# A change to a kernel

A Trainium2 kernel in raw Bass. Each change is traced through the code before it is run; then its result is given, and at the end why.

## The inputs

From the reference program:

~~~python
D_MODEL = 1024
BATCH = 1
SEQ = 512
DEPTH = 1
HEAD_DIM = 64
NSA_HEADS = 8
NSA_KV_GROUPS = 2
FOX_HEADS = 8
ROT_DIM = HEAD_DIM // 4
ROPE_THETA = 500000.0
CMP_BLOCK = 32
CMP_STRIDE = 16
SEL_BLOCK = 64
N_SEL = 8
WINDOW = 512
Q_BLOCK = 128
N_EXPERTS = 32
TOP_K = 4
D_FF = D_MODEL
SWIGLU_ALPHA = 1.702
SWIGLU_LIMIT = 7.0
MOE_BLOCK = 128
NORM_EPS = 1e-6
NEG = -1e30
FORCE_BONUS = 1e4
NSA_Q = NSA_HEADS * HEAD_DIM
NSA_KV = NSA_KV_GROUPS * HEAD_DIM
NSA_GATE = NSA_HEADS * 3
FOX_W = FOX_HEADS * HEAD_DIM
IN_SIZES = [NSA_Q, NSA_KV, NSA_KV, NSA_KV, NSA_KV, NSA_KV, NSA_KV, NSA_GATE, FOX_W, FOX_W, FOX_W, FOX_HEADS, D_MODEL, D_MODEL]
IN_COLS = sum(IN_SIZES)
IN_SPLITS = [int(v) for v in np.cumsum(IN_SIZES)[:-1]]
kernel_name = 'hybrid_nsa_fox_moe_block'
_drawn_inputs = setup_inputs
def setup_inputs(seed: int = 0) -> dict:
    key = jax.random.key(seed)
    ks = jax.random.split(key, 20)
    L, D, E, F = DEPTH, D_MODEL, N_EXPERTS, D_FF
    nrm = lambda k, shape: jax.random.normal(k, shape, jnp.float32)
    return {
        'x': nrm(ks[0], (BATCH, SEQ, D)),
        'positions': jax.random.randint(ks[1], (BATCH, 1), 0, 1024, jnp.int32) + jnp.arange(SEQ, dtype=jnp.int32)[None, :],
        'norm1_g': 1.0 + 0.02 * nrm(ks[2], (L, D)),
        'w_in': nrm(ks[3], (L, D, IN_COLS)) * D ** -0.5,
        'cmp_pos_emb': 0.1 * nrm(ks[4], (L, 2, CMP_BLOCK, HEAD_DIM)),
        'cmp_w1': nrm(ks[5], (L, 2, CMP_BLOCK * HEAD_DIM, HEAD_DIM)) * (CMP_BLOCK * HEAD_DIM) ** -0.5,
        'cmp_w2': nrm(ks[6], (L, 2, HEAD_DIM, HEAD_DIM)) * HEAD_DIM ** -0.5,
        'fox_f_bias': 2.0 + 0.5 * nrm(ks[7], (L, FOX_HEADS)),
        'w_proj_nsa': nrm(ks[8], (L, NSA_Q, D)) * NSA_Q ** -0.5,
        'w_proj_fox': nrm(ks[9], (L, FOX_W, D)) * FOX_W ** -0.5,
        'w_out': nrm(ks[10], (L, D, D)) * D ** -0.5,
        'norm2_g': 1.0 + 0.02 * nrm(ks[11], (L, D)),
        'router_w': nrm(ks[12], (L, D, E)) * D ** -0.5,
        'router_b': 0.01 * nrm(ks[13], (L, E)),
        'expert_w1': nrm(ks[14], (L, E, D, 2 * F)) * D ** -0.5,
        'expert_b1': 0.01 * nrm(ks[15], (L, E, 2 * F)),
        'expert_w2': nrm(ks[16], (L, E, F, D)) * F ** -0.5,
        'expert_b2': 0.01 * nrm(ks[17], (L, E, D)),
        'norm_f_g': 1.0 + 0.02 * nrm(ks[18], (D,)),
    }
def setup_inputs(seed=0):
    import zlib
    import numpy as np
    out = dict(_drawn_inputs(seed))
    spreads = {}
    factors = {'expert_b1': 8.0, 'expert_b2': 8.0, 'norm_f_g': 2.908}
    for name, (base, spread) in spreads.items():
        noise = np.random.default_rng([zlib.crc32(name.encode()), seed]).standard_normal(out[name].shape)
        drawn = base * np.exp(spread * noise) if base else spread * noise
        out[name] = __import__('jax').numpy.asarray(drawn.astype(out[name].dtype))
    for name, factor in factors.items():
        out[name] = (out[name] * factor).astype(out[name].dtype)
    return out
~~~

## The kernel

This version passes the check below. Parts that the changes do not touch are left out, as marked.

~~~python
from contextlib import ExitStack
import numpy as np
import concourse.bass as bass
from concourse import mybir
F32 = mybir.dt.float32
BF16 = mybir.dt.bfloat16
F16 = mybir.dt.float16
I32 = mybir.dt.int32
ALU = mybir.AluOpType
ACT = mybir.ActivationFunctionType
AX = mybir.AxisListType
P = 128
S = 512
D = 1024
NT = S // P
NK = D // P
# ... lines 17 to 23 left out
E = 32
TOPK = 4
F = D
TG = 32
NG = 3
CAP = NG * TG
MAX_EXTRA = (TOPK * S - 1) // (CAP + 1)
# ... lines 31 to 34 left out
HOT_PARTS = ((0, 4), (4, 16), (16, E))
# ... lines 36 to 52 left out
class Steps:
    def __init__(self, eng, sem):
        self.eng, self.sem, self.n, self.turn = eng, sem, 0, 0
    def link(self, ins):
        ins.then_inc(self.sem, 1)
        self.n += 1
        self.eng.wait_ge(self.sem, self.turn + self.n)
    def enter(self, i, per):
        self.turn, self.first, self.per = i * per, self.n, per
    def leave(self, turns):
        assert self.n - self.first == self.per, (self.n - self.first, self.per)
        self.turn, self.n = 0, self.first + turns * self.per
# ... lines 65 to 91 left out
def hybrid_block(nc, x, positions, norm1_g, w_in, cmp_pos_emb, cmp_w1, cmp_w2, fox_f_bias, w_proj_nsa,
                 w_proj_fox, w_out, norm2_g, router_w, router_b, expert_w1, expert_b1, expert_w2,
                 expert_b2, norm_f_g, rope_freqs, out):
    with ExitStack() as ctx:
        def sb(name, shape, dt=F32):
            return ctx.enter_context(nc.sbuf_tensor(name, shape, dt))
        def sem(name):
            return ctx.enter_context(nc.semaphore(name))
# ... lines 100 to 170 left out
        ps = ctx.enter_context(nc.psum_tensor("ps", [P, 8, 512], F32))
        o_bank = ps[:, O_BANK, :]
        def work(b):
            return ps[:, b, :]
        def scores(h, t):
            bank, at = {3: (0, 0), 2: (1, 0), 0: (1, 384), 1: (2, 0)}[t]
            return ps[:, 3 * h + bank, at:at + P * (t + 1)]
# ... lines 178 to 190 left out
        dve_step = sem("dve_step")
# ... lines 192 to 231 left out
        x2_d = nc.dram_tensor("x2", (S + 1 + CAP, D), F32, kind="Internal").ap()
# ... lines 233 to 248 left out
        one_hot = qk_f[:, 0:E * CAP // 2].bitcast(F16).rearrange("p (e s) -> p e s", e=E)
# ... lines 250 to 254 left out
        value = v_sel[:, :, :].rearrange("p a b -> p (a b)")[:, NK * E:2 * NK * E].bitcast(F16).rearrange(
            "p (t e v) -> p t e v", t=NT, v=4)
        no_value = rt[3][:, 3].rearrange("p t e -> p (t e)")[:, 0:2 * E].bitcast(F16)
        slot_no = rt[3][:, 2].rearrange("p t e -> p (t e)")[:, 0:CAP]
        r_bias, one_e = (rt[3][:, 0, n, :] for n in range(2))
        cum, many, one_row, count = (rt[3][:, 1, n, :] for n in range(4))
        earlier, ones = (v_win[:, n, :].bitcast(F16)[:, 0:P] for n in range(2))
# ... lines 262 to 264 left out
        now_gate, pad_of = small2[:, 48:50], small2[0:CAP, 50:51]
# ... lines 266 to 274 left out
        row_of, row_pad = v_fox[0:CAP, 0, 0:2 * E].rearrange("p (v e) -> p v e", v=2), v_fox[0:CAP, 0, 2 * E:3 * E]
        gate_y = v_fox[:, 1, 0:2 * E].rearrange("p (n e) -> p n e", n=2)
        split = v_fox[0:CAP, 2, :].rearrange("p (e v) -> p e v", v=4)
        zero_sb = hT_f[0:CAP, 3 * D:4 * D]
        ov = [mix_f[:, 1024 * n:1024 * n + NX * E].rearrange("p (o e) -> p o e", o=NX) for n in range(2)]
        ov_o, ov_e, ov_s = (cmp_neg[:, :, :, :].rearrange("p a b c -> p (a b c)")[:, NX * n:NX * n + NX] for n in range(3))
        def halves(v):
            return [v[:, 1024 * n:1024 * n + 1024] for n in range(v.shape[1] // 1024)]
        oTn_f = oT_nsa[:, :, :].rearrange("p a s -> p (a s)")
        oTf_f = oT_fox[:, :, :].rearrange("p a s -> p (a s)")
        xg = halves(oTn_f)
        xT = [v[:, 0:NK * CAP].rearrange("p (c m) -> p c m", c=NK) for v in halves(oTf_f)]
        gT = [v[:, 0:2 * NG * P].rearrange("p (g m) -> p g m", g=2 * NG) for v in halves(hT_f[:, 0:2048])]
        yb = [v[:, 0:768] for v in halves(hT_f[:, 2048:4096])]
        gt_b, up_b, sg_b, act_b = (v[:, 0:NG * 256].rearrange("p (g n) -> p g n", g=NG) for v in halves(mix_f))
        y_in = [ring[:, 2 * t:2 * t + 2, :].rearrange("p a b -> p (a b)").rearrange("p (k d) -> p k d", k=TOPK)
                for t in range(NT)]
        gf_b = xs[:, 0, :]
        hc_g, hc_u = ps[:, 0:NG, 0:256], ps[:, 0:NG, 256:512]
        y_ps = ps[:, 4:6, :].rearrange("p a b -> p (a b)")[:, 0:768]
        x2_half = x2_d.rearrange("a (h d) -> (a h) d", h=2)
        x2_quarter = x2_d.rearrange("a (h d) -> (a h) d", h=4)
        def turned_x2(u, c, end):
            return ps[:, 5 if u == 2 * NT - 1 and c >= 2 else u, c * P:end * P]
        def routed(t, n):
# ... lines 300 to 305 stand in the diff
        w_mix_loaded = [sem("w_mix_loaded%d" % b) for b in range(2)]
        w_o_loaded = sem("w_o_loaded")
        b_loaded = sem("b_loaded")
        router_loaded = sem("router_loaded")
        mix_full = sem("mix_full")
        mix_sig = sem("mix_sig")
        mix_free = sem("mix_free")
        mix_used = sem("mix_used")
        out_full = sem("out_full")
        x2_ready = sem("x2_ready")
        rs2_ready = sem("rs2_ready")
        x2T_full = sem("x2T_full")
        x2T_ready = sem("x2T_ready")
        w_r_ready = sem("w_r_ready")
        logits_full = sem("logits_full")
        chosen_ready = sem("chosen_ready")
        shifted = sem("shifted")
        expd_ready = sem("expd_ready")
        gates_ready = sem("gates_ready")
        x2_stored = sem("x2_stored")
        pos_full = sem("pos_full")
# ... lines 327 to 332 stand in the diff
        consts2 = sem("consts2")
        table_stored = sem("table_stored")
        idx_ready = sem("idx_ready")
        slab_loaded = [sem("slab_loaded%d" % b) for b in range(12)]
        w1_used = sem("w1_used")
        w2_used = sem("w2_used")
        now_ready = sem("now_ready")
        xg_loaded = [sem("xg_loaded%d" % b) for b in range(2)]
        xT_full = sem("xT_full")
        xT_ready = sem("xT_ready")
        gt_ready = sem("gt_ready")
        hc_free = sem("hc_free")
        sg_ready = sem("sg_ready")
        act_ready = sem("act_ready")
        gT_full = sem("gT_full")
        gT_ready = sem("gT_ready")
        y_ready = sem("y_ready")
        y_stored = [sem("y_stored%d" % b) for b in range(2)]
        extra_ready = sem("extra_ready")
        ov_hot = sem("ov_hot")
        ov_now = sem("ov_now")
        ov_w = sem("ov_w")
        ov_xg = sem("ov_xg")
        ov_pe = sem("ov_pe")
# ... lines 357 to 372 left out
        def _(sp):
# ... lines 374 to 479 left out
            def load_slab(e, c):
                if c < NK:
                    src = expert_w1[0].rearrange("e (c p) n -> e p c n", p=P)
                    src = src[bass.ds(e, 1), :, c, :] if not isinstance(e, int) else src[e:e + 1, :, c, :]
                    src = src.rearrange("e p n -> (e p) n")
                    dst = ring[:, c, :]
                else:
                    src = expert_w2[0].rearrange("e (s k p) n -> e p s k n", p=P, k=2)
                    src = src[bass.ds(e, 1), :, c - NK, :, :] if not isinstance(e, int) else src[e:e + 1, :, c - NK, :, :]
                    src = src.rearrange("e p k n -> (e p) k n")
                    dst = ring[:, c, :].rearrange("p (k n) -> p k n", k=2)
                sp.dma_start(dst, src).then_inc(slab_loaded[c], 16)
# ... lines 492 to 514 left out
            def load_w1(e):
                for c in range(NK):
                    sp.wait_ge(w1_used, NK * (e - 1) + c + 1)
# ... lines 518 to 531 left out
            with sp.Fori(0, MAX_EXTRA) as o:
                with sp.If(total > o):
# ... lines 534 to 536 left out
                    sp.sem_inc(sp_took, 1)
# ... lines 538 to 545 left out
                    sp.sem_inc(sp_took, 1)
# ... lines 547 to 555 left out
        def _(pool):
            step = Steps(pool, pool_step)
            def take(semaphore, value):
                pool.wait_ge(semaphore, value)
                pool.sem_inc(pool_took, 1)
# ... lines 561 to 612 left out
            step.link(pool.iota(value[:, :, :, 0], pattern=[[P, NT], [0, E]], base=1, channel_multiplier=1,
                                allow_small_or_imprecise_dtypes=True))
            step.link(pool.memset(minus_half, -0.5))
            step.link(pool.memset(no_value, 0.0))
            step.link(pool.iota(pad_of, pattern=[[0, 1]], base=S + 1, channel_multiplier=1,
                                allow_small_or_imprecise_dtypes=True))
            pool.iota(slot_no, pattern=[[1, CAP]], base=-int(UNPLACED), channel_multiplier=0,
# ... lines 620 to 635 left out
            pool.wait_ge(idx_ready, 1)
            pool.wait_ge(table_stored, 16 * (NT + 1))
            for b in range(2):
                pool.indirect_dma_start(out=xg[b][0:CAP, :], out_offset=None, in_=table_d,
                                        in_offset=bass.IndirectOffsetOnAxis(ap=idx_x[0:CAP, b:b + 1], axis=0))\
                    .then_inc(xg_loaded[b], 16)
            def now_gather(e, b):
                col = idx_x[:, e:e + 1] if isinstance(e, int) else idx_x[:, bass.ds(e, 1)]
                pool.tensor_copy(now_x[b][0:CAP, :], col[0:CAP, :]).then_inc(now_ready, 1)
            def gathered(b):
                pool.indirect_dma_start(out=xg[b][0:CAP, :], out_offset=None, in_=table_d,
                                        in_offset=bass.IndirectOffsetOnAxis(ap=now_x[b][0:CAP, :], axis=0))\
                    .then_inc(xg_loaded[b], 16)
            def now_scatter(e, b):
                for cols, now in ((idx_half, now_half), (idx_quarter, now_quarter)):
                    col = cols[:, e:e + 1] if isinstance(e, int) else cols[:, bass.ds(e, 1)]
                    pool.tensor_copy(now[b], col).then_inc(now_y_ready, 1)
            def scattered(b, count):
                pool.indirect_dma_start(out=x2_half, out_offset=bass.IndirectOffsetOnAxis(ap=now_half[b], axis=0),
                                        in_=yb[b][:, 0:512], in_offset=None, compute_op=ALU.add).then_inc(y_stored[b], 16)
                pool.indirect_dma_start(out=x2_quarter, out_offset=bass.IndirectOffsetOnAxis(ap=now_quarter[b], axis=0),
                                        in_=yb[b][:, 512:768], in_offset=None, compute_op=ALU.add).then_inc(y_stored[b], 16)
                pool.wait_ge(y_stored[b], 32 * count)
            def picked(to, e, b, signal):
                row = pick[:, e, :] if isinstance(e, int) else pick[:, bass.ds(e, 1), :].rearrange("p a m -> p (a m)")
                pool.tensor_copy(to[:, b, :], row).then_inc(signal, 1)
# ... lines 662 to 668 stand in the diff
                if more:
                    now_gather(e + 2, b)
                    take(now_ready, e + 1)
                    gathered(b)
                picked(pick_up, e + 1, o, pick_up_ready)
                if not (isinstance(count, int) and count == 0):
                    take(y_ready, e)
                    picked(pick_down, e + 1, o, pick_down_ready)
                    now_scatter(e - 1, o)
                    take(now_y_ready, 2 * e)
# ... lines 679 to 684 stand in the diff
            block(E - 3, 1, True, E // 2 - 1)
            block(E - 2, 0, False, E // 2 - 1)
            take(y_ready, E - 1)
            now_scatter(E - 2, 0)
            take(now_y_ready, 2 * E - 2)
            scattered(0, E // 2)
            take(y_ready, E)
            now_scatter(E - 1, 1)
            take(now_y_ready, 2 * E)
            scattered(1, E // 2)
            pool.wait_ge(extra_ready, 1)
            total = pool.value_load(extra[0:1, NX:NX + 1], min_val=0, max_val=MAX_EXTRA)
            pool.sem_inc(ov_over, 1)
            with pool.Fori(0, MAX_EXTRA) as o:
                with pool.If(total > o):
                    for b in range(2):
                        pool.wait_ge(y_stored[b], 32 * E // 2)
                    e = pool.value_load(extra[0:1, bass.ds(o, 1)], min_val=0, max_val=E - 1)
                    picked(pick_up, e, 0, ov_pick)
                    picked(pick_down, e, 0, ov_pick)
                    take(ov_now, 6 * o + 6)
                    pool.indirect_dma_start(out=xg[0][0:CAP, :], out_offset=None, in_=table_d,
                                            in_offset=bass.IndirectOffsetOnAxis(ap=now_x[0][0:CAP, :], axis=0))\
# ... lines 708 to 714 left out
                    pool.sem_inc(ov_over, 1)
        @block.scalar
        def _(act):
# ... lines 718 to 747 left out
            for name, dst in (("ks", q_plain), ("kw", q_rope)):
# ... lines 749 to 753 left out
                act.sem_inc(raw_k_ready, 1)
# ... lines 755 to 766 left out
            def take_gate(fills, c, n, name):
                b, k = fills(name)
                dst = gate_raw[:, c, n, :] if isinstance(c, int) else \
# ... lines 770 to 772 left out
            def take_gates(c):
                take_gate(pre, c, 0, "gn%d" % c)
                take_gate(pre, c, 1, "gf%d" % c)
            take_gates(0)
# ... lines 777 to 780 left out
            take_gates(1)
# ... lines 782 to 784 left out
            take_gates(2)
# ... lines 786 to 793 left out
            act.sem_inc(q_ready, 1)
            take_gates(3)
# ... lines 796 to 806 left out
            act.sem_inc(half_free, 2)
            act.sem_inc(o_free, 1)
            def nsa(i, last):
# ... lines 810 to 819 left out
                if not last:
                    act.wait_ge(pool_rope, i + 3)
                    take_q(f, "q", q_plain, SCALE)
                    act.sem_inc(q_ready, 1)
# ... lines 824 to 827 left out
                act.activation(oT_nsa[:, i, :] if isinstance(i, int) else
# ... lines 829 to 833 left out
            def fox_qk(f):
                take_q(f, "fq", q_fox, SCALE)
                take_q(f, "fk", k_fox, 1.0)
                act.sem_inc(fox_qk_ready, 1)
            fox_qk(Fills(N_FOX_PRE, FOX_BODY))
            def fox(j, last):
# ... lines 840 to 846 left out
                act.activation(oT_fox[:, j, :] if isinstance(j, int) else
# ... lines 848 to 890 left out
            def take_b_up(e):
                act.wait_ge(w1_used, NK * e + 1)
                act.activation(b_up, ps[:, NG, :], ACT.Copy).then_inc(b_up_ready, 1)
# ... lines 894 to 896 left out
            def take_y(e, b, k):
                act.wait_ge(w2_used, 4 * e + 4)
                if not (isinstance(k, int) and k == 0):
                    act.wait_ge(y_stored[b], 32 * k)
                act.wait_ge(idx_ready, 6)
                for n, cols in enumerate((slice(0, 512), slice(512, 768))):
                    gate = gate_y[:, n, e:e + 1] if isinstance(e, int) else gate_y[:, n, bass.ds(e, 1)]
# ... lines 904 to 921 left out
            act.sem_inc(ov_act, 2)
            with act.Fori(0, MAX_EXTRA) as o:
                with act.If(total > o):
# ... lines 925 to 927 left out
                    act.activation(b_up, ps[:, NG, :], ACT.Copy).then_inc(b_up_ready, 1)
# ... lines 929 to 942 left out
        def _(pe):
            def bank(fills, name):
                b, n = fills(name)
                if not (isinstance(n, int) and n == 0):
# ... lines 947 to 989 left out
            def swapped(fills, names, src):
                for g, name in enumerate(names):
                    w, full = bank(fills, name)
                    pe.sem_inc(pe_took, 1)
# ... lines 994 to 1030 left out
            def turned(u, h):
                pe.wait_ge(normed, 4 * u + 4)
                for k, blocks in enumerate(PT_FILLS):
                    for n, (kt, t) in enumerate(blocks):
                        last = pe.transpose(ps[:, 3 * h + k, n * P:(n + 1) * P],
                                            probs[:, h, P_OFF[t] + kt * P:P_OFF[t] + (kt + 1) * P], ident[:, :])
                    last.then_inc(turned_ready, 1)
            def valued(u, h, row, v, first, last):
                pe.wait_ge(pT_ready, 3 * u + 3)
                for n, kt in enumerate((0, 1, 2, 3)):
                    at = PT_OFF[kt] * P
                    ins = pe.matmul(o_bank[row:row + DH, kt * P:S], v(kt), pT[:, h, at:at + S - kt * P],
                                    start=(first and n == 0), stop=(last and n == 3))
# ... lines 1044 to 1046 left out
            pe.sem_inc(pT_free, 2)
            pe.sem_inc(pcT_used, 1)
            pe.wait_ge(rope_done, 3)
            pe.wait_ge(cmp_ready, 2)
            def part(fills, name, w_c, first, end):
                w, full = bank(fills, name) if first == 0 else (work(WORK), work_full[WORK])
                for c in range(first, end):
                    ins = pe.matmul(w, w_c(c), hT[:, c, :], start=(c == 0), stop=(c == NK - 1))
                if end == NK:
                    ins.then_inc(full, 1)
            def part_gate(fills, name, n, first, end):
                part(fills, name, lambda c: w_gate[0][n][:, c, :], first, end)
            def part_q(fills, loaded, first, end):
                if first == 0:
                    pe.wait_ge(w_q_loaded, loaded)
                part(fills, "q", lambda c: w_q[:, c, :], first, end)
# ... lines 1063 to 1155 left out
            pe.sem_inc(mix_used, 2)
            pe.sem_inc(mix_free, 2)
            with pe.Fori(0, NK // 2) as i:
                for b in range(2):
# ... lines 1160 to 1162 left out
                    matmuls(ps[:, 4 * b + 2, :], lambda c: w["pn"][:, c, :], lambda c: oT_nsa[:, c, :], PAIRS)
                    matmuls(ps[:, 4 * b + 3, :], lambda c: w["pf"][:, c, :], lambda c: oT_fox[:, c, :], PAIRS)\
# ... lines 1165 to 1181 left out
                                    start=(n == 0 and c == 0), stop=(n == 1 and c == 3))
                if n:
                    ins.then_inc(logits_full, 1)
            def count_earlier(t):
                pe.wait_ge(chosen_ready, t + 1)
                for r in range(t, NT + 1 if t == NT - 1 else t + 1):
                    last = min(r, NT - 1)
                    for s in range(last + 1):
                        ins = pe.matmul(routed(t, 1 + r - t), earlier if s == r else ones, chosen[:, s, :],
                                        start=(s == 0), stop=(s == last))
                ins.then_inc(pos_full, 1)
            def fill_table(t, part):
                pe.wait_ge(hot_ready, t + part + 1)
                if t < NT - 1:
                    pe.wait_ge(gates_ready, t + 1)
                if t == 0:
                    for bank_ in range(2):
                        pe.matmul(ps[0:CAP, bank_, 0:4 * E], one_hot[:, 0, :], no_value, start=True, stop=False,
                                  skip_group_check=True)
                for e in range(*(HOT_PARTS[part] if t == NT - 1 else (0, E))):
                    v = 1 if t == NT - 1 else 4
                    ins = pe.matmul(table_of(e, e + 1)[:, 0, 0:v], one_hot[:, e, :], value[:, t, e, 0:v],
                                    start=False, stop=(t == NT - 1), skip_group_check=True)
# ... lines 1205 to 1212 stand in the diff
                for at in range(2):
                    for q in range(4):
                        g = q // 2 if at == 0 else 2
                        ins = pe.matmul(ps[TG * q:TG * q + TG, bank_, first + at * n:first + (at + 1) * n],
                                        ident[0:CAP, TG * g:TG * g + TG], rows, start=True, stop=True, tile_position=(0, TG * q))
                return ins
            for u in range(2 * NT):
                t, n = u // 2, u % 2
                for k in range(NK):
                    ins = pe.matmul(ps[:, u, :], mixT[:, k, t * P:(t + 1) * P], w_o[k][:, n * 512:(n + 1) * 512],
                                    start=(k == 0), stop=(k == NK - 1))
                    if k == NK - 1:
                        ins.then_inc(out_full, 1)
                    if u and k == 1:
                        turn_x2(u - 1)
                    if u >= 3 and n and k == 1:
                        count_earlier(t - 1)
                    if u and k == 4:
                        route(u - 1)
                    if u >= 3 and n and k == 6:
                        fill_table(t - 1, 0)
            turn_x2(2 * NT - 1)
            route(2 * NT - 1)
# ... lines 1236 to 1243 stand in the diff
                for n in range(2):
                    for c in range(4):
                        ins = pe.transpose(ps[:, 6 + n, c * CAP:(c + 1) * CAP],
                                           xg[b][0:CAP, (4 * n + c) * P:(4 * n + c + 1) * P], ident[0:CAP, 0:CAP])
                    yield ins
            def turn_x(e, b, k):
                pe.wait_ge(xg_loaded[b], 16 * k + 16)
                if not isinstance(e, int) or e > 1:
                    pe.wait_ge(gT_ready, 2 * e - 2)
                for ins in turned_x(b):
                    ins.then_inc(xT_full, 1)
            def wide(c):
                return c.rearrange("p (n m) -> p n m", n=2)
            def up(b, loaded, used):
                for j in range(4):
                    cols = bias[:, 0:2 * F].rearrange("p (n j m) -> p n j m", n=2, j=4)[:, :, j, :]
                    pe.matmul(wide(ps[TG * j:TG * j + TG, NG, :]), pick_up[:, b, :], cols, start=True, stop=True,
                              tile_position=(0, TG * j))
                for c in range(NK):
                    loaded(c)
                    for g in range(NG):
                        for j in range(4):
                            ins = pe.matmul(wide(ps[TG * j:TG * j + TG, g, :]), xT[b][:, c, TG * g:TG * g + TG], up_slab(c, j),
                                            start=(c == 0), stop=(c == NK - 1), tile_position=(0, TG * j))
                    used(c, ins)
            def down(b, loaded, used):
                for q in range(4):
                    n = q % 2
                    pe.matmul(ps[TG * q:TG * q + TG, 4, :], pick_down[:, b, :], bias[:, 2 * F + n * 512:2 * F + (n + 1) * 512],
                              start=True, stop=False, tile_position=(0, TG * q))
                for q in range(4):
                    pe.matmul(ps[TG * q:TG * q + TG, 5, 0:256], pick_down[:, b, :], bias[:, 2 * F + q * 256:2 * F + (q + 1) * 256],
                              start=True, stop=False, tile_position=(0, TG * q))
                for c in range(NK):
                    j, h = c // 2, c % 2
                    if h == 0:
                        loaded(j)
                    for q in range(4):
                        at = h * D + (q % 2) * 512
                        pe.matmul(ps[TG * q:TG * q + TG, 4, :], gT[b][:, 2 * (q // 2) + h, TG * j:TG * j + TG],
                                  ring[:, NK + j, at:at + 512], start=False, stop=(c == NK - 1), tile_position=(0, TG * q))
                    for q in range(4):
                        at = h * D + q * 256
                        ins = pe.matmul(ps[TG * q:TG * q + TG, 5, 0:256], gT[b][:, 4 + h, TG * j:TG * j + TG],
                                        ring[:, NK + j, at:at + 256], start=False, stop=(c == NK - 1),
                                        tile_position=(0, TG * q))
                    if h:
                        used(j, ins)
            def turned_act():
                for n in range(2):
                    for k in range(NG):
                        g, h = (NG * n + k) // 2, (NG * n + k) % 2
                        ins = pe.transpose(ps[:, 6 + n, k * P:(k + 1) * P], act_b[:, g, h * P:(h + 1) * P], ident[:, :])
                    yield ins
            def turn_act(e):
                for ins in turned_act():
                    ins.then_inc(gT_full, 1)
            def expert(e, b, k, more, before):
                pe.wait_ge(xT_ready, 2 * e + 2)
# ... lines 1303 to 1312 stand in the diff
                    pe.wait_ge(xT_ready, 2 * e + 4)
                pe.wait_ge(act_ready, e + 1)
                turn_act(e)
            def second(e, b):
# ... lines 1317 to 1328 stand in the diff
            with pe.Fori(0, (E - 4) // 2) as i:
                expert(2 * i + 3, 1, i + 1, True, True)
                expert(2 * i + 4, 0, i + 2, True, True)
            expert(E - 1, 1, E // 2 - 1, False, True)
            second(E - 1, 1)
            pe.wait_ge(extra_ready, 1)
            pe.wait_ge(y_ready, E)
            total = pe.value_load(extra[0:1, NX:NX + 1], min_val=0, max_val=MAX_EXTRA)
            with pe.Fori(0, MAX_EXTRA) as o:
                with pe.If(total > o):
                    e = pe.value_load(extra[0:1, bass.ds(o, 1)], min_val=0, max_val=E - 1)
                    pe.wait_ge(ov_hot, o + 1)
                    for t in range(NT):
                        ins = pe.matmul(ps[0:CAP, 4, 0:4], one_hot[:, t, :], value[:, t, bass.ds(e, 1), :].rearrange("p a v -> p (a v)"),
                                        start=(t == 0), stop=(t == NT - 1))
                    ins.then_inc(ov_pe, 1)
                    pe.wait_ge(ov_now, 6 * o + 2)
                    spread_rows(4, 4, 2, ov_row[0:CAP, 0:2]).then_inc(ov_pe, 1)
                    pe.wait_ge(ov_xg, 16 * o + 16)
                    *_, ins = turned_x(0)
                    ins.then_inc(ov_pe, 1)
                    pe.wait_ge(ov_pick, 2 * o + 2)
                    pe.wait_ge(ov_dve, 4 * o + 1)
                    pe.wait_ge(ov_w, 192 * o + 192)
                    up(0, lambda c: None, lambda c, ins: ins.then_inc(ov_pe, 1) if c == NK - 1 else None)
# ... lines 1354 to 1360 left out
        def _(dve):
            step = Steps(dve, dve_step)
            def take(semaphore, value):
                dve.wait_ge(semaphore, value)
                dve.sem_inc(dve_took, 1)
            def mean_square(to, ss, eps):
                return dve.tensor_scalar(to, ss, 1.0 / D, eps, ALU.mult, ALU.add)
            def inverse_root(ss, r, t1, t2, count):
                dve.sem_inc(mean_sq, 1)
# ... lines 1370 to 1392 left out
            dve.sem_inc(angles, 1)
# ... lines 1394 to 1455 left out
            dve.sem_inc(cmp_ready, 2)
# ... lines 1457 to 1473 left out
            def take_pT(u, h):
                dve.wait_ge(pT_free, u + 1)
                at = 0
                for k, blocks in enumerate(PT_FILLS):
                    dve.wait_ge(turned_ready, 3 * u + k + 1)
                    m = len(blocks) * P
                    dve.tensor_copy(pT[:, h, at:at + m], ps[:, 3 * h + k, 0:m]).then_inc(pT_ready, 1)
                    at += m
                dve.wait_ge(pT_ready, 3 * u + 3)
                dve.sem_inc(half_free, 1)
            dve.wait_ge(consts, 5)
            def gate_of(i, h, branch):
                n = h * HPG * 3 + branch
                return gates[:, n + 3 * i:n + 3 * i + 1, :] if isinstance(i, int) else gates[:, bass.ds(3 * i + n, 1), :]
            def nsa(i, last):
# ... lines 1489 to 1514 left out
                for h in range(2):
# ... lines 1516 to 1519 left out
                    dve.sem_inc(pcT_ready, 1)
# ... lines 1521 to 1531 left out
            def take_v(f):
                for k, name in enumerate(("fv0", "fv1")):
# ... lines 1534 to 1538 left out
                    dve.sem_inc(fox_v_ready, 1)
# ... lines 1540 to 1565 left out
            for c in range(NK):
# ... lines 1567 to 1569 left out
                dve.tensor_tensor(gate_sig[b], gate_sig[b], ps[:, 4 * b + 2:4 * b + 4, :], ALU.mult).then_inc(mix_free, 1)
# ... lines 1571 to 1576 left out
            def add_x(u):
# ... lines 1578 to 1580 left out
                dve.tensor_tensor(sl, sl, ps[:, u, :], ALU.add).then_inc(x2_ready, 1)
# ... lines 1582 to 1610 left out
            def weigh(t):
# ... lines 1612 to 1616 left out
                step.link(dve.reciprocal(r_sum[:, one], r_sum[:, one]))
                step.link(dve.tensor_scalar(gate, gate, r_sum[:, one], None, ALU.mult))
                step.link(dve.tensor_copy(value[:, t, :, 1], gate))
                step.link(dve.tensor_tensor(rest, gate, value[:, t, :, 1], ALU.subtract))
                step.link(dve.tensor_scalar(value[:, t, :, 2], rest, PIECE, None, ALU.mult))
                step.link(dve.scalar_tensor_tensor(more, rest, PIECE, value[:, t, :, 2], ALU.mult, ALU.subtract))
                dve.tensor_scalar(value[:, t, :, 3], more, PIECE, None, ALU.mult).then_inc(gates_ready, 1)
            def place(t):
                dve.wait_ge(pos_full, t + 1)
                step.link(dve.scalar_tensor_tensor(placed_at[:, t, :], chosen[:, t, :], -UNPLACED,
                                                   routed(t, 1), ALU.mult, ALU.add))
            def mark(t, part):
                first, end = HOT_PARTS[part] if t == NT - 1 else (0, E)
                wide = [P, end - first, CAP]
                dve.tensor_tensor(one_hot[:, first:end, :], slot_no.unsqueeze(1).broadcast_to(wide),
                                  placed_at[:, t, first:end].unsqueeze(2).broadcast_to(wide), ALU.is_equal).then_inc(hot_ready, 1)
            def take_table(part):
                first, end = ((0, HOT_PARTS[0][1]), (HOT_PARTS[0][1], E))[part]
                dve.wait_ge(table_full, NT if part == 0 else NT + 2)
                from_ = table_of(first, end)[:, :, 0]
                dve.tensor_copy(idx_x[0:CAP, first:end], from_).then_inc(idx_ready, 1)
            def joined(to, parts):
                yield dve.scalar_tensor_tensor(to, parts[2], 1.0 / PIECE, parts[1], ALU.mult, ALU.add)
                yield dve.scalar_tensor_tensor(to, to, 1.0 / PIECE, parts[0], ALU.mult, ALU.add)
# ... lines 1641 to 1650 stand in the diff
                    if n:
                        ins.then_inc(rows_ready, 1)
                    else:
                        step.link(ins)
            add_x(0)
            add_x(1)
            for t in range(NT):
                if t == NT - 1:
                    u = 2 * NT - 1
                    dve.wait_ge(x2T_full, u + 1)
                    dve.tensor_copy(x2T[u % 2][:, 2:4, :], turned_x2(u, 2, 4).rearrange("p (c m) -> p c m", c=2))\
                       .then_inc(x2T_ready, 1)
                rooted(t)
                refined(t)
                choose(t)
                if t < NT - 1:
                    shift(t)
                    add_x(2 * t + 2)
                    weigh(t)
                place(t)
                if t:
                    dve.wait_ge(table_full, t)
                mark(t, 0)
                if t < NT - 1:
                    add_x(2 * t + 3)
            shift(NT - 1)
            take_table(0)
# ... lines 1678 to 1686 stand in the diff
            def after_first():
                dve.wait_ge(table_full, NT + 4)
                at = [ps[:, 4, E * n:E * (n + 1)] for n in range(4)]
                slot_rows(idx_half, idx_quarter, at[0], at[2], idx_ready)
                for n in range(2):
                    dve.tensor_copy(gate_y[:, n, :], at[2 * n + 1]).then_inc(idx_ready, 1)
                step.link(dve.tensor_scalar(many, count, float(CAP), None, ALU.is_gt))
                for m in range(2, S // CAP + 1):
                    step.link(dve.scalar_tensor_tensor(many, count, float(m * CAP), many,
                                                       ALU.is_gt, ALU.add))
                step.link(dve.tensor_tensor_scan(cum, one_row, many, 0.0, ALU.mult, ALU.add))
                wide = [P, NX, E]
                step.link(dve.tensor_tensor(ov[0], cum.unsqueeze(1).broadcast_to(wide),
                                            ov_o.unsqueeze(2).broadcast_to(wide), ALU.is_le))
                step.link(dve.tensor_tensor(ov[1], ov[0], many.unsqueeze(1).broadcast_to(wide), ALU.mult))
                step.link(dve.tensor_reduce(ov_e, ov[0], AX.X, ALU.add))
                step.link(dve.tensor_reduce(ov_s, ov[1], AX.X, ALU.add))
                step.link(dve.tensor_tensor(ov_s, ov_o, ov_s, ALU.subtract))
                step.link(dve.tensor_scalar(ov_s, ov_s, float(CAP), float(CAP), ALU.mult, ALU.add))
                step.link(dve.tensor_copy(extra[:, 0:NX], ov_e[0:1, :]))
                dve.tensor_copy(extra[:, NX:NX + 1], cum[0:1, E - 1:E]).then_inc(extra_ready, 1)
            def scaled(b, n, signal):
                dve.tensor_tensor(xT[b][:, 4 * n:4 * n + 4, :], ps[:, 6 + n, 0:4 * CAP].rearrange("p (c m) -> p c m", c=4),
                                  g2[:, 4 * n:4 * n + 4].unsqueeze(2).broadcast_to([P, 4, CAP]), ALU.mult).then_inc(signal, 1)
# ... lines 1711 to 1716 left out
            def clip_gate():
                return dve.tensor_scalar(gt_b, gt_b, LIMIT, None, ALU.min)
            def clip_up():
                return dve.tensor_scalar(up_b, up_b, LIMIT, -LIMIT, ALU.min, ALU.max)
            def expert(e, b, more):
                dve.wait_ge(w1_used, NK * e + NK)
                dve.wait_ge(b_up_ready, e + 1)
                biased(gt_b, hc_g, 0).then_inc(glu_ready, 1)
                dve.wait_ge(glu_ready, 4 * e + 1)
                clip_gate().then_inc(gt_ready, 1)
                biased(up_b, hc_u, 1).then_inc(glu_ready, 1)
                dve.wait_ge(glu_ready, 4 * e + 2)
                clip_up().then_inc(glu_ready, 1)
                dve.wait_ge(glu_ready, 4 * e + 3)
                dve.sem_inc(hc_free, 1)
                if more:
                    take_x(e + 1, 1 - b)
                dve.wait_ge(sg_ready, e + 1)
                dve.tensor_tensor(sg_b, sg_b, gt_b, ALU.mult).then_inc(glu_ready, 1)
                dve.wait_ge(glu_ready, 4 * e + 4)
                dve.scalar_tensor_tensor(act_b, up_b, 1.0, sg_b, ALU.add, ALU.mult).then_inc(act_ready, 1)
                for n in range(2):
                    dve.wait_ge(gT_full, 2 * e + n + 1)
# ... lines 1740 to 1747 stand in the diff
            expert(E - 1, 1, False)
            total = dve.value_load(extra[0:1, NX:NX + 1], min_val=0, max_val=MAX_EXTRA)
            dve.wait_ge(gT_ready, 2 * E)
            with dve.Fori(0, MAX_EXTRA) as o:
                with dve.If(total > o):
                    for b in range(2):
                        dve.wait_ge(y_stored[b], 32 * E // 2)
                    take(ov_over, o + 1)
                    e = dve.value_load(extra[0:1, bass.ds(o, 1)], min_val=0, max_val=E - 1)
                    dve.tensor_scalar(ov_at, placed_at[:, :, bass.ds(e, 1)].rearrange("p t a -> p (t a)"),
                                      ov_s[:, bass.ds(o, 1)], None, ALU.subtract).then_inc(ov_part, 1)
                    dve.wait_ge(ov_part, 14 * o + 1)
                    dve.tensor_tensor(one_hot[:, 0:NT, :], slot_no.unsqueeze(1).broadcast_to([P, NT, CAP]),
                                      ov_at.unsqueeze(2).broadcast_to([P, NT, CAP]), ALU.is_equal).then_inc(ov_hot, 1)
                    dve.wait_ge(ov_pe, 6 * o + 1)
                    dve.tensor_copy(now_x[0][0:CAP, :], ps[0:CAP, 4, 0:1]).then_inc(ov_now, 1)
                    dve.tensor_copy(ov_split[0:CAP, :], ps[0:CAP, 4, 0:4]).then_inc(ov_part, 1)
                    dve.wait_ge(ov_part, 14 * o + 2)
                    for n, ins in enumerate(valid_row(ov_row[0:CAP, 0:1], ov_split[0:CAP, 0:1], ov_pad[0:CAP, 0:1])):
                        ins.then_inc(ov_part, 1)
                        dve.wait_ge(ov_part, 14 * o + 3 + n)
                    for n, ins in enumerate(joined(ov_row[0:CAP, 1:2], [ov_split[0:CAP, v:v + 1] for v in range(1, 4)])):
                        ins.then_inc(ov_now if n else ov_part, 1)
# ... lines 1771 to 1773 left out
                    slot_rows(now_half[0], now_quarter[0], ps[:, 4, 4:5], ps[:, 4, 6:7], ov_now)
                    for n in range(2):
                        dve.tensor_copy(now_gate[:, n:n + 1], ps[:, 4, 5 + 2 * n:6 + 2 * n]).then_inc(ov_now, 1)
# ... lines 1777 to 1780 left out
                    dve.sem_inc(ov_dve, 1)
# ... lines 1782 to 1789 left out
                    dve.sem_inc(ov_dve, 1)
# ... lines 1791 to 1795 left out
                    for n in range(2):
                        dve.tensor_copy(gT[0][:, NG * n:NG * n + NG, :].rearrange("p c m -> p (c m)"), ps[:, 6 + n, 0:NG * P])\
                            .then_inc(ov_part, 1)
                    dve.wait_ge(ov_part, 14 * o + 14)
                    dve.sem_inc(ov_dve, 1)
# ... lines 1801 to 1826 left out
~~~

## The check

Each version is built for the chip and then run in the instruction-level simulator with its race detector on. The run must end, and the outputs must be finite and agree with the reference within bounds. A version can fail by a data race, a semaphore race, a deadlock, NaN or inf, wrong values, a read of memory that it has not written, or a refusal by the build. The simulator fills memory that was never written with NaN and refuses most reads of bytes that still belong to an earlier tile.

## Change 1, to the kernel above

~~~diff
--- before.py
+++ after.py
@@ -300,6 +300,8 @@
             return ps[:, 2 * t, n * E:(n + 1) * E]
         def table_of(e, end):
             return ps[0:CAP, 0 if end <= HOT_PARTS[0][1] else 1, 4 * e:4 * end].rearrange("p (e v) -> p e v", v=4)
+        def late_of(e, end):
+            return ps[0:CAP, 5, 3 * e:3 * end].rearrange("p (e v) -> p e v", v=3)
         b_up = mask[:, :]
         def up_slab(c, j):
             return ring[:, c, :].rearrange("p (n j m) -> p n j m", n=2, j=4)[:, :, j, :]
@@ -327,6 +329,7 @@
         hot_ready = sem("hot_ready")
         table_full = sem("table_full")
         rows_ready = sem("rows_ready")
+        parts_taken = sem("parts_taken")
         bias_hi = sem("bias_hi")
         bias_rest = sem("bias_rest")
         bias_ready = sem("bias_ready")
@@ -662,7 +665,7 @@
             picked(pick_up, 0, 0, pick_up_ready)
             for b in range(2):
                 picked(pick_down, b, b, pick_down_ready)
-            pool.wait_ge(idx_ready, 6)
+            pool.wait_ge(idx_ready, 2)
             def block(e, b, more, count):
                 o = 1 - b
                 take(xT_full, 2 * e + 2)
@@ -679,6 +682,7 @@
                     scattered(o, count)
             block(0, 0, True, 0)
             pool.wait_ge(x2_stored, 16 * (NT + 1))
+            pool.wait_ge(idx_ready, 6)
             with pool.Fori(0, E // 2 - 2) as i:
                 block(2 * i + 1, 1, True, i + 1)
                 block(2 * i + 2, 0, True, i + 1)
@@ -1205,8 +1209,10 @@
                 ins.then_inc(table_full, 1)
             def fill_gates():
                 pe.wait_ge(gates_ready, NT)
+                pe.matmul(late_of(0, E).rearrange("p e v -> p (e v)"), one_hot[:, 0, :], no_value[:, 0:3 * E], start=True, stop=False,
+                          skip_group_check=True)
                 for e in range(E):
-                    ins = pe.matmul(table_of(e, e + 1)[:, 0, 1:4], one_hot[:, e, :], value[:, NT - 1, e, 1:4],
+                    ins = pe.matmul(late_of(e, e + 1)[:, 0, :], one_hot[:, e, :], value[:, NT - 1, e, 1:4],
                                     start=False, stop=True, skip_group_check=True)
                 ins.then_inc(table_full, 1)
             def spread_rows(bank_, first, n, rows):
@@ -1236,8 +1242,6 @@
             count_earlier(NT - 1)
             for part in range(len(HOT_PARTS)):
                 fill_table(NT - 1, part)
-            pe.wait_ge(idx_ready, 2)
-            fill_gates()
             pe.wait_ge(bias_ready, 4)
             pe.wait_ge(consts2, 8)
             def turned_x(b):
@@ -1303,10 +1307,18 @@
                 if before:
                     pe.wait_ge(hc_free, e)
                 pe.wait_ge(pick_up_ready, e + 1)
-                up(b, lambda c: pe.wait_ge(slab_loaded[c], 16 * e + 16),
-                   lambda c, ins: ins.then_inc(w1_used, 1))
+                def used(c, ins):
+                    ins.then_inc(w1_used, 1)
+                    if isinstance(e, int) and e == 1 and c == NK // 2:
+                        pe.wait_ge(rows_ready, 1)
+                        spread_rows(4, 0, 2 * E, row_of.rearrange("p v e -> p (v e)")).then_inc(table_full, 1)
+                if not before:
+                    pe.wait_ge(parts_taken, 1)
+                up(b, lambda c: pe.wait_ge(slab_loaded[c], 16 * e + 16), used)
                 if more:
                     turn_x(e + 1, 1 - b, k + b)
+                if not before:
+                    fill_gates()
                 if before:
                     second(e - 1, 1 - b)
                 if more:
@@ -1317,12 +1329,13 @@
                 pe.wait_ge(gT_ready, 2 * e + 2)
                 if not (isinstance(e, int) and e == 0):
                     pe.wait_ge(y_ready, e)
+                else:
+                    pe.wait_ge(idx_ready, 6)
                 pe.wait_ge(pick_down_ready, e + 1)
                 down(b, lambda s: pe.wait_ge(slab_loaded[NK + s], 16 * e + 16),
                      lambda s, ins: ins.then_inc(w2_used, 1))
-            pe.wait_ge(rows_ready, 1)
+            pe.wait_ge(idx_ready, 2)
             turn_x(0, 0, 0)
-            spread_rows(4, 0, 2 * E, row_of.rearrange("p v e -> p (v e)")).then_inc(table_full, 1)
             expert(0, 0, 0, True, False)
             expert(1, 1, 0, True, True)
             expert(2, 0, 1, True, True)
@@ -1641,10 +1654,13 @@
             def valid_row(to, v, pad):
                 yield dve.tensor_scalar(pad, v, 0.5, pad_of, ALU.is_lt, ALU.mult)
                 yield dve.tensor_tensor(to, pad, v, ALU.add)
+            def take_parts():
+                step.link(dve.tensor_copy(split[:, HOT_PARTS[0][1]:, :], table_of(HOT_PARTS[0][1], E)))
+                step.link(dve.tensor_copy(split[:, 0:HOT_PARTS[0][1], :], table_of(0, HOT_PARTS[0][1])))
+                dve.sem_inc(parts_taken, 1)
             def take_gates():
                 dve.wait_ge(table_full, NT + 3)
-                for first, end in ((0, HOT_PARTS[0][1]), (HOT_PARTS[0][1], E)):
-                    step.link(dve.tensor_copy(split[:, first:end, :], table_of(first, end)))
+                step.link(dve.tensor_tensor(split[:, :, 1:4], split[:, :, 1:4], late_of(0, E), ALU.add))
                 for ins in valid_row(row_of[:, 0, :], split[:, :, 0], row_pad):
                     step.link(ins)
                 for n, ins in enumerate(joined(row_of[:, 1, :], [split[:, :, v] for v in range(1, 4)])):
@@ -1678,9 +1694,9 @@
             mark(NT - 1, 1)
             mark(NT - 1, 2)
             step.link(dve.tensor_copy(count, routed(NT - 1, 2)))
+            take_table(1)
+            take_parts()
             weigh(NT - 1)
-            take_table(1)
-            take_gates()
             def slot_rows(to_half, to_quarter, halves_, quarters_, signal):
                 dve.tensor_scalar(to_half, halves_, 2.0, half_of, ALU.mult, ALU.add).then_inc(signal, 1)
                 dve.tensor_scalar(to_quarter, quarters_, 4.0, quarter_of, ALU.mult, ALU.add).then_inc(signal, 1)
@@ -1740,8 +1756,9 @@
                     dve.tensor_copy(gT[b][:, NG * n:NG * n + NG, :].rearrange("p c m -> p (c m)"), ps[:, 6 + n, 0:NG * P])\
                         .then_inc(gT_ready, 1)
             take_x(0, 0)
+            expert(0, 0, True)
+            take_gates()
             after_first()
-            expert(0, 0, True)
             with dve.Fori(0, E // 2 - 1) as i:
                 expert(2 * i + 1, 1, True)
                 expert(2 * i + 2, 0, True)
~~~

### Trace

1. Hunks in diff order.
 - `late_of(e, end)` is new: PSUM bank 5, partitions 0:96, columns 0:96.
 - `parts_taken` is a new semaphore.
 - Pool: the wait `idx_ready, 6` before `block(0, ...)` becomes 2, and a wait for 6 goes in after block 0.
 - PE `fill_gates` writes `late_of` after a zeroing matmul, not `table_of` columns 1:4.
 - PE drops `idx_ready, 2` plus `fill_gates()` after the last `fill_table`.
 - PE `expert`: `used` carries `spread_rows` into expert 1 at c == 4. Expert 0 waits for `parts_taken` and calls `fill_gates` after `turn_x(1)`.
 - PE `second(0)` waits for `idx_ready, 6`. The wait before `turn_x(0)` changes from `rows_ready` to `idx_ready, 2`.
 - DVE: `take_parts` copies banks 0 and 1 to `split`, and `take_gates` adds `late_of`.
 - DVE order is now count, `take_table(1)`, `take_parts`, `weigh(3)`, `take_x(0)`, `expert(0)`, `take_gates`, `after_first`.

2. Shapes. `no_value` is 64 fp32 columns viewed as 128 f16, so `[:, 0:96]` fits. The stationary `one_hot[:, 0, :]` has 96 columns, giving [96, 96]. That is 384 bytes per partition, inside one bank. Each later matmul writes 3 columns, 3e to 3e+2, up to 95. The DVE add takes one PSUM input and one SBUF input, both [96, 32, 3], which the Trainium skill's PSUM page allows.

3. Does the zeroing work? `start=True` clears the bits of bank 5 on quadrants 0 to 2, writes 0 over columns 0:96 and sets the bits; the 32 matmuls with `start=False` then add. `one_hot` comes from `is_equal`, so it is 0 or 1, and `pool.memset(no_value, 0.0)` wrote the zeros. No printed line writes that slice of `rt[3][:, 3]` again; lines 262-264 and 266-274 are left out and could alias it.

4. Is the sum the same? For t = 0..2, `fill_table` uses v = 4, so columns 1:4 of the table hold three row blocks. For t = 3 it uses v = 1, so only column 0 gains. `late_of` gets `value[:, 3, e, 1:4]`. A slot holds one token, so each addition has at most one nonzero term. `split` columns 1:4 plus late equals the old content, and column 0 is complete because `take_table(1)` waited for `table_full >= NT + 2 = 6`.
 The columns 1:4 read by `take_parts` last saw `stop=False`. The Trainium skill's PSUM page says a synchronised read of a partial sum is allowed and that `last_mm` has no effect, and these matmuls have `skip_group_check=True`.

5. `table_full` values: fills for t = 0, 1, 2 give 3; parts 0..2 of t = 3 give 6; `fill_gates` gives 7; `spread_rows` gives 8. `take_gates` waits for 7 and `after_first` for 8. All increments come from PE in the same sequence as before.

6. Bank 6 is now written sooner, by `turn_x(0)`. Are its readers done? `routed(3, n)` is bank 6. `place(3)` and the copy into `count` are step-linked, and `take_table(1)` follows and raises `idx_ready` to 2, which PE waits for. `weigh(3)` now runs after that signal. Its printed lines touch `r_sum`, `gate`, `rest`, `more` and `value`, all SBUF; lines 1612-1616 are left out. `shift(3)` precedes the count copy. Bank 7 was read by `add_x(7)`, issued at t = 2, and by the x2T copies before routing. No printed reader remains.

7. Banks 0 to 3 in `up(0)`: the table sits in banks 0 and 1. `take_parts` links both copies, waiting for each completion, then does `dve.sem_inc(parts_taken, 1)`. PE has `pe.wait_ge(parts_taken, 1)` before `up`. `take_table` reads precede it. That overwrite is ordered.

8. Bank 5: `turn_x2(7)` put columns 256:512 there, copied by DVE with `x2T_ready` before the final routing. `fill_gates` comes much later on PE. The next writer is `down` in `second(0)`, behind `idx_ready >= 6`. The increments come on DVE: two from `take_table`, two from `slot_rows`, two from the `gate_y` copies. The value 6 therefore follows the linked read of `late_of` and every bank 4 read in `after_first`. Both banks are protected.

9. Cycle check, expert 0. PE needs `idx_ready` 2, `xg_loaded[0]` 16, `xT_ready` 2 and `pick_up_ready` 1. DVE reaches `take_x(0, 0)` without needing expert work. After `up(0)`, `turn_x(1)` needs `xg_loaded[1]` 16, from the early gathers. `fill_gates` needs `gates_ready` 4, from `weigh(3)`, which precedes `take_x(0, 0)`. `act_ready` 1, `turn_act(0)` and `gT_ready` 2 follow on DVE without any later PE step. DVE then runs `take_gates` with `table_full` at 7.

10. Cycle check, expert 1. PE needs `xT_ready` 4, given inside DVE `expert(0)`, `hc_free` 1, and `pick_up_ready` 2 from Pool block 0. Block 0 has count 0, so it neither scatters nor takes `y_ready`; its gather reads `idx_x` column 2, complete at `idx_ready` 2. At c = 4 PE waits for `rows_ready`, which DVE can raise after `expert(0)`. Spread goes to bank 4, while `up` accumulates in banks 0 to 2. DVE then completes `after_first` to 6. PE goes on to `turn_x(2)`, needing `gT_ready` 2, and `second(0)`. Pool waits for 6 only after block 0, so it blocks nobody here. No cycle.

11. Middle trip, PE i = 0, expert(3): `isinstance(e, int)` is false, so no extra spread; `before` is True, so neither the `parts_taken` wait nor `fill_gates` appears. Expert 2 has e == 2, so none either. Expert 31 is likewise unaffected.

12. SBUF overlap from the new order: `ov[0]` is `mix_f` from 0 and `ov[1]` from 1024, the same bytes as `gt_b` and `up_b`. `after_first` now writes them after `expert(0)`. ACT has finished with `gt_b` because DVE waited for `sg_ready` 1. DVE's own last reads precede `act_ready` 1, hence `gT_full`, which DVE waited for. Expert 1 writes `gt_b` only after the linked reductions of `ov`. `sg_b` and `act_b` start at 2048 and 3072, beyond NX * 32 columns from 1024, given `halves` of 1024 and MAX_EXTRA = 2047 // 97 = 21. No conflict.

13. Other buffers of `after_first` and `take_gates` must be clear of expert 0: `split`, `row_of` and `gate_y` are in `v_fox`; `count`, `cum` and `many` in `rt[3]`; `one_hot`, which `fill_gates` reads, in `qk_f`, also read by the overflow loop. Expert 0 writes `mix_f`, `hT_f`, `oT_fox` and `mask`, and the gathers write `oT_nsa`. The homes of `half_of` and `quarter_of` are in lines left out, but the overflow loop uses `slot_rows` again after all experts.

14. Step counts: the moved links are outside any printed `enter`/`leave`, so `Steps.n` rises in emission order and each wait matches its own increment.

15. Forecast: no fault follows from the printed lines. The riskiest new access is `up(0)` overwriting banks 0 and 1 early, closed by `pe.wait_ge(parts_taken, 1)`. Next is `down` over banks 4 and 5, closed by `pe.wait_ge(idx_ready, 6)`. The remaining doubt is an unseen alias of `no_value` or an unseen reader of bank 6. A pass is expected.

Verdict before the run: it passes the check (chance of passing: 83 in 100).

### Result

The version passed the check. It also gave the right result on a Trainium2 chip.

## Why change 1 passed

A near version failed with a data race:

~~~text
PsumBankConflict: PSUM bank conflict (core 0): PE WRITE(ps) and the earlier DVE READ(ps) both use PSUM bank 6, partitions 0-31, and nothing orders them: the earlier instruction is DVE instruction #589 and engine PE is only synchronized with DVE instructions through #588.
Prior Instruction I-5571 : DVE TensorCopy out=[dt.float32@kT_win_set+736:[[1024, 128], [1, 32]]] in=[dt.float32@ps_set+3136:[[4096, 128], [1, 32]]]  update:S[dve_step]++1
[cut]
~~~

From that version to this one:

~~~diff
--- before.py
+++ after.py
@@ -1335,4 +1335,5 @@
                 down(b, lambda s: pe.wait_ge(slab_loaded[NK + s], 16 * e + 16),
                      lambda s, ins: ins.then_inc(w2_used, 1))
+            pe.wait_ge(idx_ready, 2)
             turn_x(0, 0, 0)
             expert(0, 0, 0, True, False)
~~~

The most exposed point is PE's first `turn_x(0, 0, 0)`, whose transposes write `ps[:, 6 + n, ...]`. Bank 6 also holds `routed(3, 2)`, which DVE copies in `step.link(dve.tensor_copy(count, routed(NT - 1, 2)))`.

The change moved `fill_gates()` into expert 0 without the `idx_ready, 2` wait that stood ahead of it, and moved the `rows_ready` wait from before `turn_x(0)` into expert 1. In the kernel before the change, both waits were released only after the count copy. The new `pe.wait_ge(idx_ready, 2)` replaces them. The second increment comes from `take_table(1)`, which DVE issues only after the linked count copy has completed.

The near version lacks exactly that line. Its message names DVE #589, a TensorCopy reading `ps_set+3136` over 128 x 32: 6 x 512 + 64 = 3136, which is bank 6, columns 64:96, the count copy. PE was ordered only through #588, likely the last `mark(NT - 1, 2)`, whose `hot_ready` PE waits for in `fill_table`.

The deciding rule, that two engines on one PSUM bank and quadrant must be ordered, is stated by the message and by the Trainium skill's PSUM page. The other early writes are held by `parts_taken` (banks 0 and 1) and by `idx_ready, 6` (banks 4 and 5). The full version passed the simulator and gave the right result on the chip; the near version's chip behaviour is not run.

The trace in hindsight. Step 6 decided it: it found that bank 6 is written sooner, that the count copy is step-linked, and that `take_table(1)` then raises `idx_ready` to 2, the wait PE makes. One sentence of step 9 is wrong in its wording: it puts `turn_act(0)` on DVE, but `turn_act(e)` is PE code, and `gT_ready` 2 needs its transposes; PE reaches them after `act_ready` 1 without waiting for `take_gates`, so the step's conclusion that there is no cycle stands. Step 15 ranks `up(0)` as riskiest, while the near version broke at the bank 6 write of step 6.

Step 3 (aliases of `no_value`), step 6 (lines 1612-1616), step 12 (`NX` is not printed) and step 13 (`half_of`, `quarter_of`) rested partly on left-out lines. The pass and the chip's right result settle the doubts for the inputs run, including an unseen reader of bank 6.

To carry over. When a change removes or moves a wait on one engine, list every PSUM bank that engine writes next, and find for each bank's last reader on another engine a remaining wait that its completion must precede.
